# A change to a kernel

A Trainium2 kernel in raw Bass. Each change is traced through the code before it is run; then its result is given, and at the end why.

## The inputs

From the reference program:

~~~python
D_MODEL = 1024
BATCH = 1
SEQ = 256
DEPTH = 1
CHUNK = 64
N_ATTN_HEADS = 8
HEAD_DIM = 64
ATTN_WIDTH = N_ATTN_HEADS * HEAD_DIM
CONV_GROUPS = 8
CONV_WIDTH_CH = 512
CONV_K = 3
Q_BLOCK = 128
FFN_HIDDEN = int(math.ceil(8 * D_MODEL / 3 / 256) * 256)
RMS_EPS = 1e-6
_COLS = [ATTN_WIDTH, ATTN_WIDTH, ATTN_WIDTH, N_ATTN_HEADS,
         CONV_WIDTH_CH, CONV_WIDTH_CH, CONV_WIDTH_CH,
         D_MODEL, D_MODEL]
IN_COLS = sum(_COLS)
_SPLITS = list(np.cumsum(_COLS)[:-1])
MEM_LEN = 256
RET_HEADS = 4
RET_HEAD_DIM = 128
RET_WIDTH = RET_HEADS * RET_HEAD_DIM
DIFF_HEADS = 4
DIFF_HALF_DIM = 64
DIFF_V_DIM = 2 * DIFF_HALF_DIM
DIFF_WIDTH = DIFF_HEADS * DIFF_V_DIM
MIX_WIDTH = RET_WIDTH + DIFF_WIDTH
IN_COLS_2 = 4 * RET_WIDTH + 3 * DIFF_WIDTH
MEM_HEADS = 4
MEM_HEAD_DIM = D_MODEL // MEM_HEADS
D_FF = 2816
CHUNK_2 = 128
EPS = 1e-6
NEG_BIG = -1e30
_drawn_inputs = setup_inputs
def setup_inputs(seed=0):
    out = dict(first_inputs(seed))
    for name, value in second_inputs(seed + 1).items():
        if name != "x":
            out[name + "_2"] = value
    return out
def setup_inputs(seed=0):
    import zlib
    import numpy as np
    out = dict(_drawn_inputs(seed))
    spreads = {}
    factors = {'norm_ffn1_2': 8.0,
     'norm_mix_2': 4.164,
     'ret_norm_2': 8.0,
     'diff_q_norm_2': 8.0,
     'diff_k_norm_2': 8.0,
     'diff_norm_2': 64.0,
     'norm_mem_q_2': 8.0,
     'norm_mem_kv_2': 8.0,
     'mem_q_norm_2': 8.0,
     'mem_k_norm_2': 8.0,
     'norm_ffn2_2': 26.08,
     'norm_out_2': 8.384}
    for name, (base, spread) in spreads.items():
        noise = np.random.default_rng([zlib.crc32(name.encode()), seed]).standard_normal(out[name].shape)
        drawn = base * np.exp(spread * noise) if base else spread * noise
        out[name] = __import__('jax').numpy.asarray(drawn.astype(out[name].dtype))
    for name, factor in factors.items():
        out[name] = (out[name] * factor).astype(out[name].dtype)
    return out
~~~

## The kernel

This version passes the check below. Parts that the changes do not touch are left out, as marked.

~~~python
from contextlib import ExitStack
import concourse.bass as bass
from concourse import mybir
F32 = mybir.dt.float32
F32R = mybir.dt.float32r
ALU = mybir.AluOpType
ACT = mybir.ActivationFunctionType
AX = mybir.AxisListType.X
P = 128
T = 256
D = 1024
KD = D // P
# ... lines 13 to 18 left out
Q, K, V, GB, GC, HC, GATE_C, GATE_A = 0, 2, 4, 6, 8, 10, 12, 16
BR0, BR1, OUT1, MEMK = 20, 22, 24, 28
FFN = [32, 67, 128]
MEMV = [65, 100]
DQ, DK, DV, RQ, RK, RV, RG = 102, 104, 106, 108, 110, 112, 114
OUT2, MEMQ, OUTM = 116, 120, 124
# ... lines 25 to 31 stand in the diff
    for i, c in enumerate(chunks):
        b = (first + i) % 2
        BEFORE[c] = next((x for x in reversed(BANK) if BANK[x] == b), None)
        BANK[c] = b
        FREED[c] = sum((x in BY_ACT) == (c in BY_ACT) for x in BANK)
through_banks(range(Q, BR0))
through_banks(range(MEMK, MEMK + 4))
through_banks(range(MEMV[0], MEMV[0] + 2))
through_banks(range(MEMV[1], MEMV[1] + 2))
through_banks(range(DQ, RG + 2))
through_banks(range(MEMQ, MEMQ + 4))
for f in range(2):
    AFTER_FFN[MEMV[f]] = AFTER_FFN[MEMV[f] + 1] = f
S_FFN0, S_FFN1, S_MIX2, S_MEMQ, S_FFN2, S_OUT = range(6)
LAST = [OUT1 + 4, FFN[0] + FFN_CHUNKS, FFN[1] + FFN_CHUNKS, OUT2 + 4, OUTM + 4, FFN[2] + FFN_CHUNKS]
N_X0, N_MEM, N_POST0, N_FFN0, N_POST1, N_FFN1, N_MIX2, N_MEMQ, N_FFN2, N_OUT = range(10)
# ... lines 48 to 54 left out
G_FFN1, G_MIX2, G_MEMQ, G_MEMKV, G_FFN2 = 32, 40, 48, 56, 64
CONV, RETN, DIFN, MQN, MKN, DQN, DKN, LAMQ, LAMK, BF = 80, 92, 93, 94, 96, 98, 99, 100, 101, 102
C_ID, C_ONE, C_HALVES, C_TRI, C_CAUSAL, C_END = 0, 128, 256, 384, 640, 896
def build(nc, a, out):
    with ExitStack() as ctx:
        def sb(name, shape, dt=F32):
            return ctx.enter_context(nc.sbuf_tensor(name, shape, dt))
        def sem(name):
            return ctx.enter_context(nc.semaphore(name))
# ... lines 64 to 66 left out
        x_n = sb("x_n", [P, 2, D])
        act_both = sb("act_both", [P, KD, 2, T], F32R)
        act_hi, act_lo = act_both[:, :, 0, :], act_both[:, :, 1, :]
# ... lines 70 to 89 left out
        const = sb("const", [P, C_END])
        table = sb("table", [P, 8, T])
        par_rows = sb("par_rows", [P, P])
        par = sb("par", [P, P])
        first_rows = sb("first_rows", [KD, P])
        first_gain = sb("first_gain", [P, KD])
        wf = sb("wf", [P, KD, 8])
# ... lines 97 to 102 left out
        idle = L0[:, 0, :]
# ... lines 104 to 119 left out
        sel = table[:, 0:4, :].rearrange("p a b -> p (a b)").rearrange("p (h m) -> p h m", h=8)
# ... lines 121 to 123 left out
        wf_hi4, wf_lo4 = (w.rearrange("p k (g n) -> p k g n", g=4)[:, :, :, 0:8] for w in (wf_hi, wf_lo))
        wf4 = wf[:, :, None, :].to_broadcast([P, KD, 4, 8])
        alibi, decay = table[:, 0:4, :], table[:, 4:8, :]
        k_sq = [gate[:, 4 + 2 * t:6 + 2 * t, :].rearrange("p a b -> p (a b)") for t in range(2)]
        k_n = [gate[:, 2 * t:2 * t + 2, :].rearrange("p a b -> p (a b)") for t in range(2)]
# ... lines 129 to 138 left out
        ident = const[:, C_ID:C_ID + P]
# ... lines 140 to 157 left out
        up_banks, gate_banks = (ctx.enter_context(nc.psum_tensor(n, [P, 2, 512], F32)) for n in ("up_banks", "gate_banks"))
        bank = [x[:, i, :] for x in (up_banks, gate_banks) for i in range(2)]
        bank += [ctx.enter_context(nc.psum_tensor(f"bank{i}", [P, 512], F32))[:, :] for i in range(4, 8)]
        pair = [b.rearrange("p (a t) -> p a t", a=2) for b in bank]
        quad = [b.rearrange("p (a t) -> p a t", a=4) for b in bank]
        UP, SUM, AUX, ACC = 0, 2, 3, 4
# ... lines 164 to 170 stand in the diff
        landed = [sem(f"landed{i}") for i in range(RING)]
        half_landed, half_hi_done, half_lo_done = sem("half_landed"), sem("half_hi_done"), sem("half_lo_done")
        idle_ready = sem("idle_ready")
        hi_done, lo_done, used = sem("hi_done"), sem("lo_done"), sem("used")
        tokens_done = sem("tokens_done")
        up_free, up_free_act = sem("up_free"), sem("up_free_act")
# ... lines 177 to 180 left out
        kscaled_done, k_turned, k_done = sem("kscaled_done"), sem("k_turned"), sem("k_done")
        zeroed, par_turned, par_ready = sem("zeroed"), sem("par_turned"), sem("par_ready")
        x_turned, x_done = sem("x_turned"), sem("x_done")
# ... lines 184 to 190 stand in the diff
        rn_done, rt_done, rhi_done, rlo_done = sem("rn_done"), sem("rt_done"), sem("rhi_done"), sem("rlo_done")
        wf_hi_done, wf_lo_done = sem("wf_hi_done"), sem("wf_lo_done")
        fz_done, fexp_done, fln_done = sem("fz_done"), sem("fexp_done"), sem("fln_done")
# ... lines 194 to 211 left out
        w_in, w_in2 = a["w_in"][0], a["w_in_2"][0]
        def wait_read(engine, c):
            engine.wait_ge(up_free_act if c in BY_ACT else up_free, FREED[c])
        def token_result(engine, c, t):
            if t == 0:
                engine.wait_ge(tokens_done, TOKEN_PAIRS.index(c) + 1)
            else:
                engine.wait_ge(used, c + 2)
            return bank[UP + BANK[c + t]]
# ... lines 221 to 226 left out
        def of_x(x, q):
            return x[:, q % 2, 512 * (q // 2):512 * (q // 2) + 512]
        def parameters(engine):
            engine.wait_ge(zeroed, 1)
            def rows(r, n, src, cols=P, at=0):
                engine.dma_start(par_rows[r:r + n, at:at + cols], src).then_inc(par_landed, 16)
# ... lines 233 to 248 left out
        def store(engine, t, j):
            cols = slice(512 * j, 512 * j + 512)
            engine.dma_start(out[0, P * t:P * t + P, cols], m_n[:, t, cols]).then_inc(stored, 16)
        @block.sync
        def _(sp):
            def slot(c):
                return c % RING
            def free(c):
                if isinstance(c, int) and c < RING:
                    return
                sp.wait_ge(lo_done, c - RING + 1)
# ... lines 260 to 269 left out
            def wholes(c, w, col, n):
                for i in range(n):
                    whole(c + i, w, col + 256 * i, slot(c + i))
            def norm_rows(name):
                sp.dma_start(gain_rows[:, :], a[name][0:1, :].to_broadcast([P, D])).then_inc(rows_landed, 16)
# ... lines 275 to 277 left out
            def feed_forward(base, w_g, g_col, w_u, u_col, w_d):
                whole(base, w_g, g_col, slot(base))
                whole(base + 1, w_u, u_col, slot(base + 1))
                with sp.Fori(0, PAIRS - 2) as t:
# ... lines 282 to 284 left out
                    whole(c + 2, w_u, t * 256 + (u_col + 256), slot(base + 4))
                last = base + FFN_CHUNKS - 1
                whole(last - 3, w_g, (PAIRS - 1) * 256 + g_col, slot(last - 3))
# ... lines 288 to 303 stand in the diff
            sp.wait_ge(pv_done, 4)
            norm_rows("norm_mix_post")
            for j in range(4):
                rows(OUT1 + j, a["w_out"][0], 256 * j, 2, 0, D, slot(OUT1 + j))
            token_pair(MEMK, a["mem_w_kv_2"][0], 0)
            token_pair(MEMK + 2, a["mem_w_kv_2"][0], 512)
            sp.wait_ge(m_gained, 4)
            norm_rows("norm_ffn_post")
            feed_forward(FFN[0], a["w_gate_up"][0], 0, a["w_gate_up"][0], HID, a["w_down"][0])
            token_pair(MEMV[0], a["mem_w_kv_2"][0], D)
            feed_forward(FFN[1], a["ffn1_w1_2"][0], 0, a["ffn1_w3_2"][0], 0, a["ffn1_w2_2"][0])
            token_pair(MEMV[1], a["mem_w_kv_2"][0], D + 512)
            for c, col in ((DQ, 2048), (DK, 2560), (DV, 3072), (RQ, 0), (RK, 512), (RV, 1024), (RG, 1536)):
# ... lines 317 to 325 left out
            sp.wait_ge(m_gained, 8)
            sp.wait_ge(pv_done, 6)
            norm_rows("norm_out_2")
            feed_forward(FFN[2], a["ffn2_w1_2"][0], 0, a["ffn2_w3_2"][0], 0, a["ffn2_w2_2"][0])
            for t, j in ((1, 0), (0, 0), (1, 1)):
                sp.wait_ge(nat_done[t], j + 1)
                store(sp, t, j)
            sp.wait_ge(stored, 64)
        @block.tensor
        def _(pe):
            def three(dst, w, lo_w, x, lo_x, first, last, group=True):
                pe.matmul(dst, w, x, start=first, stop=False, skip_group_check=not group)
                pe.matmul(dst, w, lo_x, start=False, stop=False, skip_group_check=not group)
                return pe.matmul(dst, lo_w, x, start=False, stop=last, skip_group_check=not group)
# ... lines 340 to 342 left out
            def up_bank_free(c):
                if c in AFTER_FFN:
                    pe.wait_ge(up_read, PAIRS * AFTER_FFN[c] + PAIRS)
                elif BEFORE[c] is not None:
                    wait_read(pe, BEFORE[c])
            def up_product(dst, place, hi, lo, ready=None, base=0, halves=False, between=None):
                wh = w_hi[:, place, :].rearrange("p (k n) -> p k n", k=KD)
# ... lines 350 to 355 stand in the diff
                else:
                    for k in range(KD):
                        if between is not None and k == 2:
                            between()
# ... lines 360 to 366 left out
            def up(c, hi, lo, ready=None, base=0, between=None):
                up_bank(c)
                up_product(pair[UP + BANK[c]], c % RING, hi, lo, ready, base, between=between)
            def up_tok(c, hi, lo, half, ready=None):
                cc = c + half
                pe.wait_ge(lo_done, cc + 1)
                wh = w_hi[:, cc % RING, :].rearrange("p (k n) -> p k n", k=4)
                wl = w_lo[:, cc % RING, :].rearrange("p (k n) -> p k n", k=4)
                for t in range(2):
                    if half == 0:
                        up_bank_free(c + t)
                    xs = slice(t * P, t * P + P)
                    for k in range(4):
                        kk = 4 * half + k
                        if ready is not None and t == 0:
                            pe.wait_ge(ready, kk + 1)
                        mm = three(bank[UP + BANK[c + t]], hi[:, kk, xs], lo[:, kk, xs], wh[:, k, :], wl[:, k, :],
                                   kk == 0, kk == KD - 1)
                    if half and t == 0:
                        mm.then_inc(tokens_done, 1)
                mm.then_inc(used, 1)
            def tokens(c, hi, lo, ready=None):
                up_tok(c, hi, lo, 0, ready)
                up_tok(c, hi, lo, 1, ready)
            def factor_rows(i, to):
                pe.wait_ge(diag_done, i + 1)
                for t in range(2):
                    mm = pe.matmul(bank[to][:, t * P:t * P + P], ones, diag[:, t, :], start=True, stop=True)
                mm.then_inc(rows_done, 1)
            def turn_x(n, h):
                for p in (2 * h, 2 * h + 1):
                    for t in range(2):
                        pe.wait_ge(x_done, 4 * n + 2 * h + max(t, p % 2) + 1)
                        for m in range(2):
                            d0 = (2 * p + m) * P
                            mm = pe.transpose(pair[ACC + p][:, m, t * P:t * P + P], x_n[:, t, d0:d0 + P], ident)
                    mm.then_inc(x_turned, 1)
# ... lines 404 to 474 left out
            def feed_forward(f, prep, norm, banks_before, extra=None, between=None):
# ... lines 476 to 501 left out
                last = base + FFN_CHUNKS - 1
                pe.wait_ge(lo_done, last - 2)
                pe.wait_ge(gate_read, n + PAIRS - 1)
                halves_product(gate_banks, (last - 3) % RING)
                pe.wait_ge(lo_done, last - 1)
                pe.wait_ge(up_read, n + PAIRS - 1)
                halves_product(up_banks, (last - 2) % RING)
                ffn_chunk(last - 1, f, PAIRS - 2, "", (last - 1) % RING)
                ffn_chunk(last, f, PAIRS - 1, "last", last % RING)
                pe.wait_ge(gate_read, n + PAIRS)
            pe.wait_ge(idle_ready, 1)
            for _ in range(10):
                pe.matmul(bank[AUX][:, 0:P], idle, idle, start=True, stop=True)
# ... lines 515 to 535 stand in the diff
            up(K, act_hi, act_lo)
            pe.wait_ge(par_ready, 2)
            pe.matmul(bank[SUM][:, 0:2], ones, lam_p, start=True, stop=True).then_inc(lam_done, 1)
            up(K + 1, act_hi, act_lo)
            pe.wait_ge(wf_lo_done, 1)
            aux(A_F)
            for k in range(KD):
                mm = three(bank[AUX][:, 0:T], wf_hi[:, k, :], wf_lo[:, k, :], act_hi[:, k, :], act_lo[:, k, :],
                           k == 0, k == KD - 1)
            mm.then_inc(aux_done, 1)
            tokens(V, act_hi, act_lo)
            up(GB, act_hi, act_lo)
            up(GB + 1, act_hi, act_lo)
# ... lines 549 to 619 left out
            for b in range(4):
                for m in range(2):
                    for t in range(2):
                        d0 = (2 * b + m) * P
# ... lines 624 to 636 left out
            def turn_keys():
                for h in range(4):
                    pe.wait_ge(kscaled_done, h + 1)
                    for i in range(2):
                        for t in range(2):
                            n0 = (2 * h + i) * P
                            mm = pe.transpose(pair[ACC + h][:, i, t * P:t * P + P], raw_k[:, t, n0:n0 + P], ident)
                    mm.then_inc(k_turned, 1)
            feed_forward(0, 2, N_FFN0, (MEMK + 2, MEMK + 3), turn_keys)
            up_tok(MEMV[0], mix_hi, mix_lo, 0)
            turn_x(S_FFN1, 0)
            turn_x(S_FFN1, 1)
            up_tok(MEMV[0], mix_hi, mix_lo, 1)
            feed_forward(1, 3, N_FFN1, (MEMV[0], MEMV[0] + 1))
            up_tok(MEMV[1], mix_hi, mix_lo, 0)
            turn_x(S_MIX2, 0)
            turn_x(S_MIX2, 1)
            up_tok(MEMV[1], mix_hi, mix_lo, 1)
# ... lines 655 to 661 stand in the diff
                for t in range(2):
                    o = 8 * t + 2 * b
# ... lines 664 to 672 stand in the diff
                mm.then_inc(aux_done, 1)
            up_tok(DV, act_hi, act_lo, 0)
            turn_diff_keys(0)
            up_tok(DV, act_hi, act_lo, 1)
            turn_diff_keys(1)
            wait_read(pe, DQ + 1)
# ... lines 679 to 681 left out
            up(RQ, act_hi, act_lo)
# ... lines 683 to 723 left out
            wait_read(pe, RV + 1)
# ... lines 725 to 734 left out
            def out2(j):
                s = slice((4 + 2 * j) % KD, (4 + 2 * j) % KD + 2)
                down(OUT2 + j, mix_hi[:, s, :], mix_lo[:, s, :], j == 0, acc_done if j == 3 else None,
                     between=turn_first if j == 3 else None)
# ... lines 739 to 766 left out
            def mem_scores(h):
                wait_read(pe, MEMQ + h)
# ... lines 769 to 781 left out
            def mem_values(h):
# ... lines 783 to 787 left out
                for e in range(2):
                    for k in range(2):
                        d0 = (2 * h + e) * P
# ... lines 791 to 793 left out
            def mem_output(h):
                pe.wait_ge(mixlo_done, 8 + 2 * h + 2)
                s = slice(2 * h, 2 * h + 2)
                down(OUTM + h, mix_hi[:, s, :], mix_lo[:, s, :], h == 0, acc_done if h == 3 else None,
                     between=(lambda: turn_x(S_FFN2, 0)) if h == 3 else None)
# ... lines 799 to 824 left out
        def _(act):
            copy, table_exp = ACT.Copy, ACT.Exp
            def hi(c):
                place = c % RING
                act.wait_ge(landed[place], 16 * (c // RING + 1))
                if c >= RING:
                    act.wait_ge(used, c - RING + 1)
                act.activation(w_hi[:, place, :], stage[:, place, :], copy).then_inc(hi_done, 1)
            def hi_in_loop(t, first):
# ... lines 834 to 836 left out
                act.activation(w_hi[:, place, :], stage[:, place, :], copy).then_inc(hi_done, 1)
            def gained(gains, col, turned, after, blocks=range(KD)):
                for b in blocks:
                    act.wait_ge(x_turned, 4 * turned + b // 2 + 1)
                    if b == 0 and after:
                        act.wait_ge(used, after)
                    act.activation(act_hi[:, b, :], pair[ACC + b // 2][:, b % 2, :], copy,
                                   scale=gains[:, col + b:col + b + 1]).then_inc(act_hi_done, 1)
            def warm(function):
                act.activation(small[:, 6:7], eps, function)
            def square(n, q, src):
                if 4 * n + q >= 3:
                    act.wait_ge(ssq_done, 4 * n + q - 2)
                act.activation(scratch[(4 * n + q) % 3], src, ACT.Square, accum_out=square_sums[n][:, q:q + 1]
                               ).then_inc(ssq_done, 1)
            def squares(n, s, quarters=range(4)):
                for q in quarters:
                    act.wait_ge(x_done, 4 * s + q + 1)
                    square(n, q, of_x(x_n, q))
# ... lines 856 to 858 left out
            def deviation(n):
                act.wait_ge(ms_done, n + 1)
                act.activation(deviations[n], mean_sq[n], ACT.Sqrt, bias=eps, scale=1.0 / D).then_inc(std_done, 1)
            def rows_out(n, of):
                act.wait_ge(rows_done, ROWS.index(n) + 1)
                act.activation(rs[:, :], bank[of][:, 0:T], copy).then_inc(rs_done, 1)
# ... lines 865 to 867 left out
            def scaled_tok(c, t, to, r):
                act.activation(to, token_result(act, c, t), copy, scale=r[:, t:t + 1]).then_inc(up_free_act, 1)
# ... lines 870 to 876 left out
            def feed_forward(f):
# ... lines 878 to 881 left out
                def hidden_hi(t, i, after, to):
                    act.wait_ge(h_done, t + (f * PAIRS + i + 1))
                    if after is not None:
                        act.wait_ge(used, after)
                    act.activation(to, h_T, copy).then_inc(ffn_hi_done, 1)
                hidden(0, 0)
                hidden_hi(0, 0, None if f == 0 else FFN[f - 1] + FFN_CHUNKS, ffn_hi[:, :, :])
                with act.Fori(0, PAIRS - 2) as t:
                    hi_in_loop(t, base + 4)
                    hidden(t, 1)
                    hi_in_loop(t, base + 5)
                    hi_in_loop(t, base + 6)
# ... lines 894 to 938 stand in the diff
            hi(5)
            hi(6)
            hi(7)
            act.wait_ge(r_done, N_X0 + 1)
            scaled_tok(V, 0, v_tok[:, 0, :], factors[N_X0])
# ... lines 944 to 948 left out
            scaled_tok(V, 1, v_tok[:, 1, :], factors[N_X0])
            act.wait_ge(table_landed, 64)
            act.activation(sel_r, sel, copy)
# ... lines 952 to 955 left out
            act.activation(negc, bank[AUX][:, T:2 * T], copy, scale=-1.0).then_inc(negc_done, 1)
# ... lines 957 to 962 left out
            def conv_hi(b):
# ... lines 964 to 966 left out
                act.activation(mix_hi[:, b, :], y_T[:, b % 2, :], copy).then_inc(mixhi_done, 1)
            def keep_probs(e, to):
                act.wait_ge(tp_done, e + 1)
                act.activation(to, quad[ACC + (e if e < 6 else e - 6) % 4], copy).then_inc(tp_free, 1)
# ... lines 971 to 986 left out
            act.dma_start(table[:, :, :], a["consts"][:, C_END + 1024:C_END + 3072].rearrange("p (h m) -> p h m", h=8)
                          ).then_inc(table_landed, 16)
            hi(19)
            hi(20)
            for b in range(4):
                act.wait_ge(pv_done, b + 1)
                act.activation(mix_hi[:, 4 + b, :], pair[ACC + b][:, 0, :], copy).then_inc(mixhi_done, 1)
# ... lines 994 to 1002 left out
            for i in range(4):
# ... lines 1004 to 1006 left out
                act.activation(act_hi[:, 2 * i:2 * i + 2, :], gate_c[:, 2 * i:2 * i + 2, :], copy).then_inc(act_hi_done, 2)
            hi(26)
            def key_read(p, t):
                src = token_result(act, MEMK + 2 * p, t)
                if p:
                    wait_read(act, MEMK + t)
# ... lines 1013 to 1016 left out
                act.activation(raw_k[:, t, 512 * p:512 * p + 512], src, copy).then_inc(up_free_act, 1)
            for b in range(KD):
# ... lines 1019 to 1021 left out
                act.activation(mix_hi[:, b, :], pair[b // 2][:, b % 2, :], copy,
                               scale=par[:, G_MEMKV + b:G_MEMKV + b + 1]).then_inc(mem_hi_done, 1)
# ... lines 1024 to 1044 left out
            wait_read(act, MEMK + 3)
# ... lines 1046 to 1067 left out
            rows_out(N_FFN1, ACC)
            hi(70)
            feed_forward(1)
            warm(ACT.Sqrt)
            squares(N_MIX2, S_MIX2)
            gained(par, G_MIX2, 3, FFN[1] + FFN_CHUNKS - 2)
# ... lines 1074 to 1076 left out
            deviation(N_MIX2)
            hi(103)
            hi(104)
            def diff_query(j):
# ... lines 1081 to 1088 stand in the diff
                s = diffk_f[:, 8 * t:8 * t + 8]
                act.activation(s, s, ACT.Sqrt, bias=diffk_eps[:, t:t + 1], scale=1.0 / 64).then_inc(kd_done, 1)
            def diff_keys(t):
                act.wait_ge(aux_done, A_DK[t] + 1)
                act.activation(k_T[:, :, t * P:t * P + P], quad[AUX], copy, scale=par[:, DKN:DKN + 1]).then_inc(aux_free, 1)
            diff_query(0)
            rows_out(N_MIX2, SUM)
# ... lines 1096 to 1112 stand in the diff
            hi(109)
            diff_keys(1)
            scaled_tok(DV, 1, v_tok[:, 1, :], factors[N_MIX2])
            hi(110)
# ... lines 1117 to 1124 left out
            warm(ACT.Sqrt)
# ... lines 1126 to 1131 left out
            def head_deviations(t, to, summed, done):
                act.wait_ge(summed, t + 1)
                s = to[:, 4 * t:4 * t + 4]
                act.activation(s, s, ACT.Sqrt, bias=eps, scale=1.0 / P).then_inc(done, 1)
# ... lines 1136 to 1142 left out
            def diff_hi(t):
                act.wait_ge(dt_done, t + 1)
                if t == 0:
                    act.wait_ge(used, MEMV[1] + 2)
                act.activation(mix_hi[:, 4:8, t * P:t * P + P], quad[AUX], copy, scale=par[:, DIFN:DIFN + 1]).then_inc(dhi_done, 1)
# ... lines 1148 to 1170 left out
            for t in range(2):
                act.wait_ge(y_done, 4 + t + 1)
                act.activation(mix_hi[:, 0:4, t * P:t * P + P], rg_s[:, :, t * P:t * P + P], copy).then_inc(rhi_done, 1)
# ... lines 1174 to 1178 left out
            def query(h):
                src = result(MEMQ + h)
                if h == 2:
                    act.wait_ge(aux_done, A_QMEM[0] + 1)
                act.activation(q_sq[h % 2][:, :, :], src, ACT.Square).then_inc(qsq_done, 1)
                for i in range(2):
                    e = act.activation(mem_T[:, 2 * h + i, :], src[:, i, :], copy, scale=par[:, MQN + i:MQN + i + 1])
                e.then_inc(up_free_act, 1)
# ... lines 1187 to 1200 left out
            def mem_out(h):
                act.wait_ge(tp_done, 9 + h + 1)
                act.activation(p_memT[:, h % 2, :, :], pair[TURN[h]], copy).then_inc(tp_free, 1)
            def mem_hi(h):
# ... lines 1205 to 1207 left out
                act.activation(mix_hi[:, 2 * h:2 * h + 2, :], pair[VALUES[h]], copy).then_inc(mixhi_done, 2)
# ... lines 1209 to 1222 left out
            mem_out(1)
            query_deviation(1)
            mem_hi(0)
# ... lines 1226 to 1231 stand in the diff
            hi(127)
            mem_hi(2)
# ... lines 1234 to 1242 stand in the diff
            rows_out(N_FFN2, ACC)
            hi(131)
            feed_forward(2)
            warm(ACT.Sqrt)
            squares(N_OUT, S_OUT)
            deviation(N_OUT)
            act.wait_ge(r_done, N_OUT + 1)
            act.wait_ge(m_gained, 12)
            for j in range(2):
                y = m_n[:, 0, 512 * j:512 * j + 512]
                act.activation(y, y, copy, scale=factors[N_OUT][:, 0:1]).then_inc(nat_done[0], 1)
# ... lines 1254 to 1256 left out
        def _(dve):
# ... lines 1258 to 1264 left out
            def lo(c):
                place = c % RING
                dve.wait_ge(hi_done, c + 1)
                dve.tensor_tensor(w_lo[:, place, :], stage[:, place, :], w_hi[:, place, :].bitcast(F32),
                                  ALU.subtract).then_inc(lo_done, 1)
            def lo_in_loop(t, first):
                place = first % RING
                dve.wait_ge(hi_done, t * 3 + (first + 1))
                dve.tensor_tensor(w_lo[:, place, :], stage[:, place, :], w_hi[:, place, :].bitcast(F32),
                                  ALU.subtract).then_inc(lo_done, 1)
            def gained(gains, col, prep, blocks=range(KD)):
                for b in blocks:
                    dve.wait_ge(act_hi_done, 8 * prep + b // 2 * 2 + 2)
                    dve.scalar_tensor_tensor(act_lo[:, b, :], pair[ACC + b // 2][:, b % 2, :], gains[:, col + b:col + b + 1],
                                             act_hi[:, b, :].bitcast(F32), ALU.mult, ALU.subtract
                                             ).then_inc(act_lo_done, 1)
# ... lines 1281 to 1294 left out
            def residual(s, q, scale=None):
                src, x = quarter(dve, s, q), of_x(x_n, q)
                if scale is None:
                    dve.tensor_tensor(x, src, x, ALU.add).then_inc(x_done, 1)
                else:
                    dve.scalar_tensor_tensor(x, src, scale, x, ALU.mult, ALU.add).then_inc(x_done, 1)
            def after_norm(n, s, rows):
                dve.wait_ge(rows_landed, 16 * rows)
                for q in range(4):
                    dve.wait_ge(ssq_done, 4 * n + q + 1)
                    gains = gain_rows[:, 512 * (q // 2):512 * (q // 2) + 512]
                    dve.tensor_tensor(of_x(m_n, q), quarter(dve, s, q), gains, ALU.mult).then_inc(m_gained, 1)
# ... lines 1307 to 1309 left out
                for q in range(4):
                    x, t = of_x(x_n, q), q % 2
                    dve.scalar_tensor_tensor(x, of_x(m_n, q), factors[n][:, t:t + 1], x, ALU.mult, ALU.add).then_inc(x_done, 1)
# ... lines 1313 to 1315 left out
            def scaled(c, to, r):
                dve.tensor_tensor(to, result(c), over(r), ALU.mult).then_inc(up_free, 1)
# ... lines 1318 to 1326 left out
            def read_scores(g, first):
# ... lines 1328 to 1331 left out
                for i in range(2):
                    m = 2 * b + i
                    src = pair[ACC + b - b % 2 + i][:, b % 2, 0:nk]
# ... lines 1335 to 1345 left out
            def feed_forward(f, extra=None):
# ... lines 1347 to 1358 left out
                def up_part(t, i, chunk, to=ffn_lo[:, :, :], of=ffn_hi[:, :, :]):
# ... lines 1360 to 1366 left out
                    dve.tensor_tensor(to, h_T, of.bitcast(F32), ALU.subtract).then_inc(ffn_lo_done, 1)
# ... lines 1368 to 1379 left out
                last = base + FFN_CHUNKS - 1
                lo(last - 1)
                gate_part(PAIRS - 2, 1)
                lo(last)
                silu_part(PAIRS - 2, 1)
                up_part(PAIRS - 2, 1, base + 3, last_lo[:, :, :], last_hi[:, :, :])
                if last + 1 < CHUNKS:
                    lo(last + 1)
                    lo(last + 2)
            dve.memset(idle, 0.0).then_inc(idle_ready, 1)
            dve.wait_ge(gain_turned, 1)
            dve.tensor_copy(first_gain[:, :], bank[SUM][:, 0:KD]).then_inc(gain_done, 1)
            def half_lo(half, ready, done):
# ... lines 1393 to 1417 stand in the diff
            dve.tensor_tensor(lam_p[0:64, 0:1], par[0:64, LAMQ:LAMQ + 1], par[0:64, LAMK:LAMK + 1], ALU.mult)
            dve.tensor_tensor(lam_p[64:P, 1:2], par[64:P, LAMQ:LAMQ + 1], par[64:P, LAMK:LAMK + 1], ALU.mult
                              ).then_inc(par_ready, 1)
            lo(4)
            scaled(K, k_T[:, 0:2, :], rs)
            lo(5)
            dve.wait_ge(lamx_done, 1)
            then(dve.tensor_tensor(lam, lam_e[:, 1:2], lam_e[:, 0:1], ALU.subtract))
            then(dve.tensor_scalar(lam, lam, -LAM_INIT, None, ALU.add))
            then(dve.tensor_scalar(par[:, DIFN:DIFN + 1], par[:, DIFN:DIFN + 1], 1.0 - LAM_INIT, None, ALU.mult))
            scaled(K + 1, k_T[:, 2:4, :], rs)
            lo(6)
            dve.wait_ge(aux_done, A_F + 1)
            dve.tensor_tensor(fz, bank[AUX][:, 0:T], rs[:, :], ALU.mult).then_inc(aux_free, 1)
# ... lines 1432 to 1437 left out
            dve.scalar_tensor_tensor(logf, fz, 0.0, fe, ALU.min, ALU.subtract).then_inc(logf_done, 1)
# ... lines 1439 to 1443 left out
            dve.tensor_copy(logf_tok[:, :, :].rearrange("p t q -> p (t q)"), bank[AUX][:, 0:2 * P]).then_inc(aux_free, 1)
# ... lines 1445 to 1509 left out
            for b in range(4):
                dve.wait_ge(mixhi_done, 4 + b + 1)
                dve.tensor_tensor(mix_lo[:, 4 + b, :], pair[ACC + b][:, 0, :], mix_hi[:, 4 + b, :].bitcast(F32),
                                  ALU.subtract).then_inc(mixlo_done, 1)
# ... lines 1514 to 1524 left out
            for j in range(2):
                dve.wait_ge(gates_done, 4 + 2 * j + 2)
                for i in range(2):
# ... lines 1528 to 1533 left out
                    dve.tensor_tensor(g, pair[ACC + 2 * j + i], g, ALU.mult).then_inc(br_free, 1)
# ... lines 1535 to 1543 left out
            for b in range(KD):
                dve.wait_ge(mem_hi_done, b // 2 * 2 + 2)
                dve.scalar_tensor_tensor(mix_lo[:, b, :], pair[b // 2][:, b % 2, :], par[:, G_MEMKV + b:G_MEMKV + b + 1],
                                         mix_hi[:, b, :].bitcast(F32), ALU.mult, ALU.subtract).then_inc(mem_lo_done, 1)
# ... lines 1548 to 1597 left out
            dve.scalar_tensor_tensor(diff_eps, std, 64 * EPS, std, ALU.mult, ALU.mult).then_inc(teps_done, 1)
            lo(105)
            lo(106)
            def groups(x):
                return x.rearrange("p (g d) -> p g d", g=8)
            def diff_key_sums(t):
                dve.wait_ge(ksq_done, t + 1)
                dve.tensor_reduce(diffk_f[:, 8 * t:8 * t + 8], groups(k_sq[t]), AX, ALU.add).then_inc(ksum_done, 1)
            def diff_key_normal(t):
# ... lines 1607 to 1621 stand in the diff
            dve.wait_ge(diff_f_done, 1)
            for g in range(4):
                read_scores(g, 8)
            softmax_max(2, L0, P)
            lo(110)
            dve.wait_ge(rs_done, 4)
            scaled(RQ, rq_T[:, 0:2, :], rs)
# ... lines 1629 to 1635 stand in the diff
                dve.tensor_scalar(odd, odd, lam, None, ALU.mult)
                first = L[:, 0:8:2, 0:nk]
                then(dve.tensor_tensor(first, first, prec[:, o:o + 8:2, None].to_broadcast([P, 4, nk]), ALU.mult))
                for h in range(4):
                    ins = dve.scalar_tensor_tensor(L[:, 2 * h, 0:nk], L[:, 2 * h + 1, 0:nk], prec[:, o + 2 * h + 1:o + 2 * h + 2],
# ... lines 1641 to 1646 stand in the diff
            scaled(RK, rk_T[:, 0:2, :], rs)
            lo(113)
            scaled(RK + 1, rk_T[:, 2:4, :], rs)
            for t in range(2):
# ... lines 1651 to 1653 left out
                dve.tensor_tensor(diff_n[:, t, :].rearrange("p (h e) -> p h e", h=4), quad[DIFF_OUT[t]],
                                  f[:, :, None].to_broadcast([P, 4, P]), ALU.mult).then_inc(dn_done, 1)
            lo(114)
            def diff_lo(t):
                dve.wait_ge(dhi_done, t + 1)
                s = slice(t * P, t * P + P)
                dve.scalar_tensor_tensor(mix_lo[:, 4:8, s], quad[AUX], par[:, DIFN:DIFN + 1], mix_hi[:, 4:8, s].bitcast(F32),
                                         ALU.mult, ALU.subtract).then_inc(dlo_done, 1)
# ... lines 1662 to 1665 left out
            dve.tensor_tensor(a_T1, quad[ACC + 2], decay[:, :, 0:P], ALU.mult).then_inc(at_done, 1)
# ... lines 1667 to 1687 left out
            for t in range(2):
                dve.wait_ge(rt_done, t + 1)
                g = rg_s[:, :, t * P:t * P + P]
                dve.scalar_tensor_tensor(g, quad[UP + t], par[:, RETN:RETN + 1], g, ALU.mult, ALU.mult).then_inc(y_done, 1)
            for t in range(2):
                dve.wait_ge(rhi_done, t + 1)
                s = slice(t * P, t * P + P)
                dve.tensor_tensor(mix_lo[:, 0:4, s], rg_s[:, :, s], mix_hi[:, 0:4, s].bitcast(F32), ALU.subtract).then_inc(rlo_done, 1)
# ... lines 1696 to 1747 left out
            lo(128)
            for q in range(3):
                residual(S_FFN2, q)
# ... lines 1751 to 1760 stand in the diff
            feed_forward(2)
            dve.wait_ge(rows_landed, 48)
            for q in range(4):
# ... lines 1764 to 1766 left out
                dve.tensor_tensor(of_x(m_n, q), of_x(x_n, q), gains, ALU.mult).then_inc(m_gained, 1)
# ... lines 1768 to 1774 left out
        def _(pool):
# ... lines 1776 to 1780 left out
            pool.memset(par_rows[:, :], 0.0).then_inc(zeroed, 1)
            pool.memset(small[:, :], 0.0).then_inc(zeroed, 1)
            pool.memset(wf_hi.bitcast(F32), 0.0).then_inc(zeroed, 1)
            pool.memset(wf_lo.bitcast(F32), 0.0).then_inc(zeroed, 1)
            pool.memset(z_T[:, :, 0:2], 0.0).then_inc(zeroed, 1)
            pool.memset(eps_t[:, :], EPS).then_inc(zeroed, 1)
# ... lines 1787 to 1791 left out
            for h in range(4):
                wait_read(pool, MEMK + h - h % 2 + 1)
# ... lines 1794 to 1797 left out
def constants():
# ... lines 1799 to 1803 left out
    sel = (i[:, None, None] == np.arange(8)[None, :, None]) * np.ones((1, 1, P))
# ... lines 1805 to 1826 left out
~~~

## The check

Each version is built for the chip and then run in the instruction-level simulator with its race detector on. The run must end, and the outputs must be finite and agree with the reference within bounds. A version can fail by a data race, a semaphore race, a deadlock, NaN or inf, wrong values, a read of memory that it has not written, or a refusal by the build. The simulator fills memory that was never written with NaN and refuses most reads of bytes that still belong to an earlier tile. The race detector takes semaphore waits and drains, with what follows from them, as order. Queue order serves between TensorE's matmuls and transposes, except in the row-tile case below; on another engine it does not order a compute instruction's write after an earlier compute instruction's read, whatever the distance. It also counts as data races, when nothing orders them, two engines on one PSUM bank and 32-partition quadrant, reads included; two matmuls from different row tiles of one tiling mode into one bank and quadrant; and two Pool instructions in which different Q7 cores both read or both write the same 16 partitions, the cores being counted from each operand's start partition. A wait on an engine's compute instruction covers its earlier compute instructions. Most reads of SBUF or PSUM bytes last written under another tensor's name are refused, padding included.

## Change 1, to the kernel above

~~~diff
--- before.py
+++ after.py
@@ -25,7 +25,7 @@
 CHUNKS = 161
 FFN_CHUNKS = 3 * PAIRS
 BANK, BEFORE, FREED, AFTER_FFN = {}, {}, {}, {}
-BY_ACT = {V, V + 1, *range(MEMK, MEMK + 4), MEMV[0], MEMV[0] + 1, MEMV[1], MEMV[1] + 1, DQ, DQ + 1, RV, RV + 1,
+BY_ACT = {V, V + 1, *range(MEMK, MEMK + 4), MEMV[0], MEMV[0] + 1, MEMV[1], MEMV[1] + 1, DQ, DQ + 1, DK, DK + 1, RV, RV + 1,
           DV, DV + 1, *range(MEMQ, MEMQ + 4)}
 TOKEN_PAIRS = [V, MEMK, MEMK + 2, MEMV[0], MEMV[1], DK, DV, RV]
 def through_banks(chunks, first=0):
@@ -164,7 +164,8 @@
         gate_halves, up_halves = (x[:, :, :].rearrange("p m (s t) -> p m t s", s=2) for x in (gate_banks, up_banks))
         SCORES, TURN, VALUES = (ACC, ACC + 1, UP, UP + 1), (ACC + 2, SUM, SUM, UP), (ACC + 3, AUX, AUX, UP + 1)
         DIFF_OUT, RET_OUT = (ACC + 3, SUM), (SUM, AUX)
-        x_landed, const_landed, par_landed = sem("x_landed"), sem("const_landed"), sem("par_landed")
+        x_landed = [sem(f"x_landed{i}") for i in range(2)]
+        const_landed, par_landed = sem("const_landed"), sem("par_landed")
         ident_landed = sem("ident_landed")
         gain_landed, gain_turned, gain_done = sem("gain_landed"), sem("gain_turned"), sem("gain_done")
         wf_landed, mem_landed, table_landed = sem("wf_landed"), sem("mem_landed"), sem("table_landed")
@@ -184,7 +185,7 @@
         act_hi_done, act_lo_done = sem("act_hi_done"), sem("act_lo_done")
         aux_done, aux_free = sem("aux_done"), sem("aux_free")
         teps_done, dqsq_done, diff_f_done = sem("teps_done"), sem("dqsq_done"), sem("diff_f_done")
-        ksq_done, ksum_done, kd_done = sem("ksq_done"), sem("ksum_done"), sem("kd_done")
+        ksq_done, ksum_done, kd_done, kn_done = sem("ksq_done"), sem("ksum_done"), sem("kd_done"), sem("kn_done")
         dsum_done, dd_done, dn_done = sem("dsum_done"), sem("dd_done"), sem("dn_done")
         dt_done, dhi_done, dlo_done = sem("dt_done"), sem("dhi_done"), sem("dlo_done")
         rsum_done, rmean_done, rsq_done, rd_done = sem("rsum_done"), sem("rmean_done"), sem("rsq_done"), sem("rd_done")
@@ -288,16 +289,23 @@
                 whole(last - 2, w_u, (PAIRS - 1) * 256 + u_col, slot(last - 2))
                 for i in range(2):
                     rows(last - 1 + i, w_d, (PAIRS - 2 + i) * 256, 2, 0, D, slot(last - 1 + i))
-            for t in range(2):
-                sp.dma_start(x_n[:, t, :], a["x"][0, t * P:t * P + P, :]).then_inc(x_landed, 16)
             for half, done in enumerate((half_landed, landed[0])):
+                cols = slice(512 * half, 512 * half + 512)
+                for t in range(2):
+                    sp.dma_start(x_n[:, t, cols], a["x"][0, t * P:t * P + P, cols]).then_inc(x_landed[half], 16)
                 sp.dma_start(stage[:, 0, half * CH // 2:(half + 1) * CH // 2].rearrange("p (k n) -> p k n", k=KD // 2),
                              w_in.rearrange("(k p) n -> p k n", p=P)[:, half * KD // 2:(half + 1) * KD // 2, 0:2 * P]
                              ).then_inc(done, 16)
-            wholes(Q + 1, w_in, 256, 2)
+            wholes(Q + 1, w_in, 256, 1)
+            sp.dma_start(const[:, P:C_END], a["consts"][:, P:C_END]).then_inc(const_landed, 16)
+            wholes(K, w_in, 256 * 2, 1)
+            sp.dma_start(wf[:, :, :], w_in.rearrange("(k p) n -> p k n", p=P)[:, :, 1536:1544]).then_inc(wf_landed, 16)
             parameters(sp)
             wholes(K + 1, w_in, 256 * 3, 1)
             token_pair(V, w_in, 1024)
+            for r in range(0, P, 32):
+                sp.dma_start(sel[r:r + 32, :, :], a["consts"][0:32, C_END:C_END + 1024].rearrange("p (h m) -> p h m", h=8)
+                             ).then_inc(table_landed, 16)
             wholes(GB, w_in, 1544, 14)
             for i in range(4):
                 rows(BR0 + i, a["w_branch"][0, i // 2], 0, 4, 512 * (i % 2), 512, slot(BR0 + i))
@@ -350,6 +358,8 @@
                 wl = w_lo[:, place, :].rearrange("p (k n) -> p k n", k=KD)
                 if ready is None:
                     for m in range(2):
+                        if between is not None and m:
+                            between()
                         for k in range(KD):
                             mm = three(dst[:, m, :], wh[:, k, m * P:m * P + P], wl[:, k, m * P:m * P + P],
                                        hi[:, k, :], lo[:, k, :], k == 0, k == KD - 1)
@@ -515,21 +525,23 @@
             pe.wait_ge(ident_landed, 16)
             pe.wait_ge(gain_landed, 16)
             pe.transpose(bank[SUM][:, 0:KD], first_rows[:, :], ident[0:KD, 0:KD]).then_inc(gain_turned, 1)
-            pe.wait_ge(x_landed, 32)
-            for b in range(4):
-                for m in range(2):
-                    for t in range(2):
-                        d0 = (2 * b + m) * P
-                        mm = pe.transpose(pair[ACC + b][:, m, t * P:t * P + P], x_n[:, t, d0:d0 + P], ident)
-                mm.then_inc(x_turned, 1)
-            for _ in range(12):
-                pe.matmul(bank[AUX][:, 0:P], idle, idle, start=True, stop=True)
+            for half in range(2):
+                pe.wait_ge(x_landed[half], 32)
+                for b in (2 * half, 2 * half + 1):
+                    for m in range(2):
+                        for t in range(2):
+                            d0 = (2 * b + m) * P
+                            mm = pe.transpose(pair[ACC + b][:, m, t * P:t * P + P], x_n[:, t, d0:d0 + P], ident)
+                    mm.then_inc(x_turned, 1)
+                for _ in range(6 + 8 * half):
+                    pe.matmul(bank[AUX][:, 0:P], idle, idle, start=True, stop=True)
+            def first_factors():
+                pe.wait_ge(const_landed, 16)
+                factor_rows(0, SUM)
             pe.wait_ge(half_lo_done, 1)
             up_product(pair[UP], 0, act_hi, act_lo, act_lo_done, 0, halves=True)
-            pe.wait_ge(const_landed, 16)
             pe.wait_ge(gain_done, 1)
-            factor_rows(0, SUM)
-            up(Q + 1, act_hi, act_lo)
+            up(Q + 1, act_hi, act_lo, between=first_factors)
             pe.wait_ge(par_landed, 16 * 24)
             pe.wait_ge(rs_done, 1)
             pe.transpose(bank[SUM][:, 0:P], par_rows[:, :], ident).then_inc(par_turned, 1)
@@ -655,7 +667,7 @@
             up(DQ, act_hi, act_lo, act_lo_done, 32)
             factor_rows(ROWS.index(N_MIX2), SUM)
             up(DQ + 1, act_hi, act_lo)
-            up_tok(DK, act_hi, act_lo, 0)
+            tokens(DK, act_hi, act_lo)
             pe.wait_ge(dqsq_done, 2)
             aux(A_DQ)
             for b in range(4):
@@ -664,9 +676,8 @@
                     mm = pe.matmul(bank[AUX][:, o:o + 2], q_sq[b // 2][:, b % 2, t * P:t * P + P], halves[:, 0:P:64],
                                    start=True, stop=True)
             mm.then_inc(aux_done, 1)
-            up_tok(DK, act_hi, act_lo, 1)
             def turn_diff_keys(t):
-                wait_read(pe, DK + t)
+                pe.wait_ge(kn_done, t + 1)
                 aux(A_DK[t])
                 for h in range(4):
                     mm = pe.transpose(quad[AUX][:, h, :], k_n[t][:, h * P:h * P + P], ident)
@@ -894,45 +905,35 @@
                     hidden_hi(t, 1, t * 3 + (base + 4), ffn_hi[:, :, :])
                 last = base + FFN_CHUNKS - 1
                 hi(last - 1)
+                hi(last)
                 hidden(PAIRS - 2, 1)
-                hi(last)
                 hidden_hi(PAIRS - 2, 1, None, last_hi[:, :, :])
                 if last + 1 < CHUNKS:
                     hi(last + 1)
                     hi(last + 2)
             act.dma_start(ident, a["consts"][:, C_ID:C_ID + P]).then_inc(ident_landed, 16)
             act.dma_start(first_rows[:, :], a["norm_mix_pre"][0].rearrange("(k p) -> k p", p=P)).then_inc(gain_landed, 16)
-            act.dma_start(const[:, P:C_END], a["consts"][:, P:C_END]).then_inc(const_landed, 16)
-            act.dma_start(wf[:, :, :], a["w_in"][0].rearrange("(k p) n -> p k n", p=P)[:, :, 1536:1544]
-                          ).then_inc(wf_landed, 16)
-            for r in range(0, P, 32):
-                act.dma_start(sel[r:r + 32, :, :], a["consts"][0:32, C_END:C_END + 1024].rearrange("p (h m) -> p h m", h=8)
-                              ).then_inc(table_landed, 16)
             act.wait_ge(idle_ready, 1)
             act.activation(diag[:, 0, 0:1], idle[:, 0:1], copy)
-            act.wait_ge(x_landed, 32)
-            for q in range(2):
-                square(N_X0, q, of_x(x_n, q))
             first, second = slice(0, CH // 2), slice(CH // 2, CH)
             act.wait_ge(gain_done, 1)
-            gained(first_gain, 0, 0, 0, range(0, 2))
+            gained(first_gain, 0, 0, 0, range(0, 4))
             act.wait_ge(half_landed, 16)
             act.activation(w_hi[:, 0, first], stage[:, 0, first], copy).then_inc(half_hi_done, 1)
-            gained(first_gain, 0, 0, 0, range(2, 4))
+            gained(first_gain, 0, 0, 0, range(4, KD))
             act.wait_ge(landed[0], 16)
             act.activation(w_hi[:, 0, second], stage[:, 0, second], copy).then_inc(hi_done, 1)
-            gained(first_gain, 0, 0, 0, range(4, KD))
-            for q in range(2, 4):
+            act.wait_ge(zeroed, 6)
+            warm(ACT.Sqrt)
+            hi(1)
+            for q in range(4):
                 square(N_X0, q, of_x(x_n, q))
-            hi(1)
+            deviation(N_X0)
+            hi(2)
+            rows_out(N_X0, SUM)
+            hi(3)
             act.wait_ge(wf_landed, 16)
-            act.wait_ge(zeroed, 6)
             act.activation(wf_hi4, wf4, copy).then_inc(wf_hi_done, 1)
-            warm(ACT.Sqrt)
-            deviation(N_X0)
-            rows_out(N_X0, SUM)
-            hi(2)
-            hi(3)
             hi(4)
             act.wait_ge(lam_done, 1)
             act.activation(lam_e, bank[SUM][:, 0:2], table_exp).then_inc(lamx_done, 1)
@@ -1081,8 +1082,10 @@
                 src = result(DQ + j)
                 act.activation(q_sq[j][:, :, :], src, ACT.Square).then_inc(dqsq_done, 1)
                 act.activation(q_T[:, 2 * j:2 * j + 2, :], src, copy, scale=par[:, DQN:DQN + 1]).then_inc(up_free_act, 1)
-            def diff_key_squares(t):
-                act.activation(k_sq[t], token_result(act, DK, t), ACT.Square).then_inc(ksq_done, 1)
+            def diff_key_in(t):
+                src = token_result(act, DK, t)
+                act.activation(k_sq[t], src, ACT.Square).then_inc(ksq_done, 1)
+                act.activation(k_n[t], src, copy).then_inc(up_free_act, 1)
             def diff_key_deviation(t):
                 act.wait_ge(teps_done, 1)
                 act.wait_ge(ksum_done, t + 1)
@@ -1096,17 +1099,16 @@
             hi(105)
             diff_query(1)
             hi(106)
+            hi(107)
+            diff_key_in(0)
+            diff_key_in(1)
+            diff_key_deviation(0)
+            diff_key_deviation(1)
             act.wait_ge(aux_done, A_DQ + 1)
-            act.wait_ge(teps_done, 1)
             for t in range(2):
                 s = slice(8 * t, 8 * t + 8)
                 e = act.activation(diff_f[:, s], bank[AUX][:, s], ACT.Sqrt, bias=diff_eps[:, t:t + 1])
             e.then_inc(aux_free, 1)
-            diff_key_squares(0)
-            hi(107)
-            diff_key_deviation(0)
-            diff_key_squares(1)
-            diff_key_deviation(1)
             hi(108)
             diff_keys(0)
             scaled_tok(DV, 0, v_tok[:, 0, :], factors[N_MIX2])
@@ -1226,6 +1228,7 @@
             mem_hi(1)
             mem_exps(2)
             mem_exps(3)
+            warm(ACT.Sqrt)
             hi(126)
             mem_out(2)
             mem_out(3)
@@ -1234,9 +1237,10 @@
             mem_hi(3)
             hi(128)
             hi(129)
-            gained(par, G_FFN2, 5, MEMQ + 4)
-            warm(ACT.Sqrt)
-            squares(N_FFN2, S_FFN2)
+            gained(par, G_FFN2, 5, MEMQ + 4, range(0, 4))
+            squares(N_FFN2, S_FFN2, range(0, 2))
+            gained(par, G_FFN2, 5, 0, range(4, KD))
+            squares(N_FFN2, S_FFN2, range(2, 4))
             deviation(N_FFN2)
             hi(130)
             warm(ACT.Silu)
@@ -1393,25 +1397,26 @@
                 dve.wait_ge(ready, 1)
                 dve.tensor_tensor(w_lo[:, 0, half], stage[:, 0, half], w_hi[:, 0, half].bitcast(F32), ALU.subtract
                                   ).then_inc(done, 1)
+            gained(first_gain, 0, 0, range(0, 4))
             half_lo(slice(0, CH // 2), half_hi_done, half_lo_done)
-            gained(first_gain, 0, 0, range(0, 4))
+            gained(first_gain, 0, 0, range(4, KD))
             half_lo(slice(CH // 2, CH), hi_done, lo_done)
-            gained(first_gain, 0, 0, range(4, KD))
             lo(1)
-            dve.wait_ge(wf_hi_done, 1)
-            dve.wait_ge(zeroed, 6)
-            dve.tensor_tensor(wf_lo4, wf4, wf_hi4.bitcast(F32), ALU.subtract).then_inc(wf_lo_done, 1)
             mean_square(N_X0)
             inverse(N_X0)
+            dve.wait_ge(ident_landed, 16)
             spread(N_X0)
+            lo(2)
             dve.wait_ge(rs_done, 1)
             def query(c):
                 src, b = result(c), 2 * (c - Q)
                 dve.scalar_tensor_tensor(q_T[:, b:b + 2, :], src, 0.125, over(rs), ALU.mult, ALU.mult).then_inc(up_free, 1)
             query(Q)
-            lo(2)
+            dve.wait_ge(zeroed, 6)
             lo(3)
             query(Q + 1)
+            dve.wait_ge(wf_hi_done, 1)
+            dve.tensor_tensor(wf_lo4, wf4, wf_hi4.bitcast(F32), ALU.subtract).then_inc(wf_lo_done, 1)
             dve.wait_ge(par_turned, 1)
             dve.tensor_copy(par[:, :], bank[SUM][:, 0:P]).then_inc(par_ready, 1)
             dve.wait_ge(par_ready, 1)
@@ -1607,15 +1612,16 @@
                 dve.wait_ge(kd_done, t + 1)
                 f = diffk_f[:, 8 * t:8 * t + 8]
                 then(dve.reciprocal(f, f))
-                dve.tensor_tensor(groups(k_n[t]), groups(token_result(dve, DK, t)), f[:, :, None].to_broadcast([P, 8, 64]),
-                                  ALU.mult).then_inc(up_free, 1)
+                wait_read(dve, DK + t)
+                dve.tensor_tensor(groups(k_n[t]), groups(k_n[t]), f[:, :, None].to_broadcast([P, 8, 64]),
+                                  ALU.mult).then_inc(kn_done, 1)
+            lo(107)
+            diff_key_sums(0)
+            diff_key_sums(1)
+            diff_key_normal(0)
+            diff_key_normal(1)
             dve.wait_ge(aux_free, A_DQ + 1)
             dve.reciprocal(diff_f, diff_f).then_inc(diff_f_done, 1)
-            diff_key_sums(0)
-            lo(107)
-            diff_key_normal(0)
-            diff_key_sums(1)
-            diff_key_normal(1)
             lo(108)
             lo(109)
             dve.wait_ge(table_landed, 80)
@@ -1629,7 +1635,6 @@
             for g in range(4, 8):
                 read_scores(g, 8)
             softmax_max(3, L1, T)
-            lo(111)
             def difference(tile, L, nk):
                 o = inverse_sums(tile)
                 odd = prec[:, o + 1:o + 8:2]
@@ -1641,6 +1646,7 @@
                                                    L[:, 2 * h, 0:nk], ALU.mult, ALU.add)
                 ins.then_inc(p_done, 1)
             difference(2, L0, P)
+            lo(111)
             difference(3, L1, T)
             scaled(RQ + 1, rq_T[:, 2:4, :], rs)
             lo(112)
@@ -1751,10 +1757,10 @@
             gained(par, G_FFN2, 6, range(0, 2))
             residual(S_FFN2, 3)
             gained(par, G_FFN2, 6, range(2, KD))
-            lo(129)
             mean_square(N_FFN2)
             inverse(N_FFN2)
             spread(N_FFN2)
+            lo(129)
             lo(130)
             gate_sum(FFN[2] + 1)
             lo(131)
~~~

### Trace

1. Hunks in order.
- `BY_ACT` gains `DK, DK + 1`: alters `FREED` and which of `up_free`/`up_free_act` is used.
- `x_landed` becomes two semaphores; `kn_done` is new.
- sync: x is loaded by column halves; const, wf and sel loads move here from the ACT queue.
- `up_product`: `between()` is called before m=1 when `ready is None`.
- PE start: transposes per half, idle matmuls into AUX, first `factor_rows` inside `up(Q + 1)`.
- PE: `tokens(DK)` in one piece; `turn_diff_keys` waits on `kn_done`.
- ACT FFN: `hi(last)` precedes the last `hidden`. ACT start reordered.
- ACT: `diff_key_in` also copies raw keys into `k_n`.
- ACT: an earlier `warm`; `N_FFN2` squares interleaved with `gained`.
- DVE: start reordered; `k_n` normalised in place; `lo(107)`, `lo(111)`, `lo(129)` moved.

2. x landing. Each half has two DMAs of 16 on its own semaphore, so 32 means both token rows landed. PE waits `x_landed[0]` then `x_landed[1]`. ACT lost its own wait; does `square(N_X0, q)` read x too early? ACT first runs `gained(..., range(4, KD))`, which waits `x_turned` up to 4, and that count follows PE's second wait. Ordered.

3. Moved loads. const and wf are issued among the first chunks; the waits that precede them on sync are at most `lo_done`/`zeroed` ones already satisfied independently. `ones` is first read in `first_factors`, behind `const_landed` 16. `ident` is a separate ACT load, and DVE now has `dve.wait_ge(ident_landed, 16)` before `spread`. ACT waits `wf_landed`; DVE reads wf behind `wf_hi_done`. sel: four DMAs give 64, which ACT awaits before `sel_r`; the later table load is issued by ACT itself after that wait and brings 80. No increment can be mistaken for another.

4. Could sync block itself? The loop places are constant over steps of three chunks, which fits RING = 3 (its line is left out). Chunk 3 then waits `lo_done` 1, chunks 4 and 5 wait 2 and 3. `lo(2)` needs `hi(2)`, which ACT issues right after `deviation(N_X0)` and before `rows_out`. sel follows chunk 5 and is wanted only at V. Free.

5. Start chain, with numbers. PE Q: `half_lo_done` 1, then `act_lo_done` per block. ACT: blocks 0-3, first half of w_hi, blocks 4-7, second half, `hi(1)`, squares, deviation. DVE: blocks 0-3 (`act_hi_done` 2, 4), `half_lo`, blocks 4-7, `half_lo`, `lo(1)`, mean, inverse, spread. PE enters `up(Q + 1)` on `lo_done` 2, runs m=0, then awaits `const_landed` and `diag_done` 1. Nothing ACT or DVE awaits up to `spread` depends on later PE work. `rows_out` then reads SUM; PE waits `rs_done` 1 before transposing par into SUM. `hi(3)` needs `used` 1, `lo(3)` needs `hi_done` 4: reached.

6. SUM is written between the two m groups of `Q + 1`. Those lie in a UP bank; SUM is another bank, so its `start=True` clears no bits of the open pair. The Trainium skill's PSUM page confines that clearing to the output's bank. m=0 ends before m=1 starts. The gain columns in SUM are read before `gain_done`, which PE awaits.

7. The `zeroed` wait on DVE now sits after `mean_square`. Might Pool's memset of `small` race? ACT waits `zeroed` 6 before `warm` and the squares; DVE's mean follows `ssq_done`, so the order carries over. `wf_lo4` comes after both `zeroed` 6 and `wf_hi_done`. `lam_p` is later still.

8. ACT and DVE share the ACC banks at the start: DVE's b=0 waits `act_hi_done` 2, by when ACT has left bank ACC; b=2 waits 4. No collision.

9. FFN `hi(last)`: base 32 and 33 chunks give last = 64. It needs `used` 62, the gate product of chunk 61. PE runs that on `lo_done` 62 and `gate_read` n+10, i.e. pairs 0-9. The ACT loop of nine trips reaches `hidden` for pair 9 and `hi(62)`, so neither needs the postponed pair 10. DVE's `lo(last)` already precedes `silu_part`. No cycle.

10. Diff keys. DK = 104. PE `tokens(DK)`: half 0 waits DQ and DQ+1, freed by `diff_query(0)` and `(1)`; half 1 needs `lo_done` 106, and `lo(105)`, `lo(106)` come earlier. ACT `hi(107)` needs `used` 105: half 0 done. `diff_key_in(0)` waits `tokens_done`, `(1)` waits `used` 106. ACT's increments run DQ, DQ+1, DK, DK+1, DV, in chunk order, so `FREED` agrees.

11. DVE: `lo(107)`, two sums on `ksq_done` 1 and 2; ACT deviations on `ksum_done`; DVE normals on `kd_done`. `wait_read(dve, DK + t)` awaits the copy's `up_free_act`, so the in-place read of `k_n` sees written bytes. PE transposes on `kn_done` t+1. ACT then takes `aux_done` A_DQ, freed in order before the A_DK entries; that matmul follows `tokens(DK)` and needs only `dqsq_done` 2. The dropped `teps_done` wait sits inside `diff_key_deviation`. DV's banks wait for DK via ACT. No cycle.

12. A remaining question: `k_sq` and `k_n` are now written before ACT has awaited `aux_done` A_DQ. If `q_sq` shared `gate` with them, PE's read would race. The definition of `q_sq` is left out; nothing printed shows such sharing.

13. `lo(111)` after `difference(2)`: that needs ACT's exps of tile 2, whose surrounding `hi` calls are left out. `hi(113)` needs only `used` 111 and `lo_done` 111, i.e. `lo(110)`, so a cycle would require `hi(114)` before those exps; not shown.

14. `N_FFN2`: ACT blocks 0-3 need x_done of quarters 0 and 1; DVE's `gained(range(0, 2))` then lets residual 3 run, PE turns the second half, ACT continues. Squares 0 and 1 need the same quarters. `lo(129)` after `spread`: `hi(129)` is earlier, and `spread` needs the squares and the deviation. The place of `scratch` is left out, so its new timing cannot be checked further.

15. Weighing: no printed line yields a failure. The riskiest new access is ACT's copy into `k_n` followed by DVE's in-place multiply, closed by `wait_read(dve, DK + t)` and `kn_done`. Residual risk is aliasing of `q_sq` or `scratch` in unseen lines. The forecast is that the version should pass.

Verdict before the run: it passes the check (chance of passing: 82 in 100).

### Result

The version passed the check. It also gave the right result on a Trainium2 chip.

## Why change 1 passed

A near version failed with a semaphore race:

~~~text
SemaphoreRace: PE (I-373) waits for semaphore $100 x_landed >= 32, which can be met by SP (I-52) (incremented it to 16), SP (I-53) (incremented it to 32) and also by SP (I-55) (incremented it to 48), SP (I-56) (incremented it to 64): on hardware the wait may pass after either.
~~~

From that version to this one:

~~~diff
--- before.py
+++ after.py
@@ -165,5 +165,6 @@
         SCORES, TURN, VALUES = (ACC, ACC + 1, UP, UP + 1), (ACC + 2, SUM, SUM, UP), (ACC + 3, AUX, AUX, UP + 1)
         DIFF_OUT, RET_OUT = (ACC + 3, SUM), (SUM, AUX)
-        x_landed, const_landed, par_landed = sem("x_landed"), sem("const_landed"), sem("par_landed")
+        x_landed = [sem(f"x_landed{i}") for i in range(2)]
+        const_landed, par_landed = sem("const_landed"), sem("par_landed")
         ident_landed = sem("ident_landed")
         gain_landed, gain_turned, gain_done = sem("gain_landed"), sem("gain_turned"), sem("gain_done")
@@ -292,5 +293,5 @@
                 cols = slice(512 * half, 512 * half + 512)
                 for t in range(2):
-                    sp.dma_start(x_n[:, t, cols], a["x"][0, t * P:t * P + P, cols]).then_inc(x_landed, 16)
+                    sp.dma_start(x_n[:, t, cols], a["x"][0, t * P:t * P + P, cols]).then_inc(x_landed[half], 16)
                 sp.dma_start(stage[:, 0, half * CH // 2:(half + 1) * CH // 2].rearrange("p (k n) -> p k n", k=KD // 2),
                              w_in.rearrange("(k p) n -> p k n", p=P)[:, half * KD // 2:(half + 1) * KD // 2, 0:2 * P]
@@ -526,5 +527,5 @@
             pe.transpose(bank[SUM][:, 0:KD], first_rows[:, :], ident[0:KD, 0:KD]).then_inc(gain_turned, 1)
             for half in range(2):
-                pe.wait_ge(x_landed, 32 * half + 32)
+                pe.wait_ge(x_landed[half], 32)
                 for b in (2 * half, 2 * half + 1):
                     for m in range(2):
@@ -923,9 +924,9 @@
             act.wait_ge(landed[0], 16)
             act.activation(w_hi[:, 0, second], stage[:, 0, second], copy).then_inc(hi_done, 1)
+            act.wait_ge(zeroed, 6)
             warm(ACT.Sqrt)
             hi(1)
             for q in range(4):
                 square(N_X0, q, of_x(x_n, q))
-            act.wait_ge(zeroed, 6)
             deviation(N_X0)
             hi(2)
~~~

The easiest place to break was splitting x into column halves: four DMAs of 16 from SP, with PE waiting for the first two while the other two may be in flight. The passing version gives each half its own count: `x_landed = [sem(f"x_landed{i}") for i in range(2)]`, increments on `x_landed[half]`, and `pe.wait_ge(x_landed[half], 32)`. Only two DMAs feed each semaphore, so 32 is their full total. The diff also moves ACT's `act.wait_ge(zeroed, 6)` ahead of `warm(ACT.Sqrt)`; the message does not concern that wait.

The near version put all four on one `x_landed` and waited for `32 * half + 32`. The message names the result. PE (I-373) waits for 32, meant for SP (I-52) and (I-53), but SP (I-55) and (I-56) can also meet it. The deciding rule is in the message: "on hardware the wait may pass after either". The Trainium skill's DMA page gives the ground: a DMA's 16 comes from engines that finish independently, completion is not FIFO per issuing engine, and so, when DMAs in flight share one semaphore, a wait for part of their total can pass before the DMAs it is meant for have landed. For a full-total wait over both DMAs of a half, one semaphore per half suffices.

With the shared count, the first transposes could likely read columns that had not landed; that outcome was not run. ACT's squares need no x wait of their own, since its `gained` over `range(4, KD)` waits for `x_turned` 4, after PE's second wait.

The trace in hindsight. The forecast was right. Step 2 decided it: two DMAs of 16 per semaphore make 32 the full total, and `x_turned` 4 covers the squares.

Step 11 is false in "needs only `dqsq_done` 2": the code also calls `aux(A_DQ)` before that matmul, and its body is left out.

Step 3 is loose, though not false, in "at most `lo_done`/`zeroed` ones": `parameters(sp)`, which holds the `zeroed` wait, comes after the const and wf loads, and chunks 0 to 2 take no `lo_done` wait with RING 3.

Steps 12, 13 and 14 rested on left-out lines (`q_sq`, tile 2's exps, `scratch`). The pass settles them for the checker; the correct chip result is one observation.

To carry over. When a change splits a load into parts awaited separately, check that, among DMAs that can be in flight together, each early wait's semaphore is fed only by that part's, with the wait at the full total through them.
